# A change to a kernel

A Trainium2 kernel in raw Bass. Each change is traced through the code before it is run; then its result is given, and at the end why.

## The inputs

From the reference program:

~~~python
D_MODEL = 1024
BATCH = 1
SEQ = 256
DEPTH = 2
N_MIXERS = 4
EPS = 1e-6
MACARON_W = 0.5
D_FF = 2816
ROPE_BASE = 10000.0
REL_BUCKETS = 32
REL_MAX_DIST = 128
MLA_HEADS = 16
MLA_Q_RANK = 384
MLA_KV_RANK = 256
MLA_NOPE = 64
MLA_ROPE = 32
MLA_V = 64
MLA_Q_BLOCK = 128
RWKV_HEAD = 64
RWKV_HEADS = D_MODEL // RWKV_HEAD
RWKV_DECAY_LORA = 64
RWKV_A_LORA = 64
RWKV_GATE_LORA = 160
RWKV_GN_EPS = 64e-5
MOBA_HEADS = 16
MOBA_HEAD_DIM = D_MODEL // MOBA_HEADS
MOBA_BLOCK = 256
MOBA_TOPK = 3
MOBA_Q_CHUNK = 32
RET_HEADS = 4
RET_DK = D_MODEL // RET_HEADS
RET_DV = 2 * D_MODEL // RET_HEADS
RET_CHUNK = 128
RET_GN_EPS = 1e-5
DEPTH_2 = 1
CTX_LEN = 256
GRID_W = 64
MIX_WIDTH = D_MODEL
HY_WIDTH = MIX_WIDTH // 2
HG_WIDTH = MIX_WIDTH - HY_WIDTH
HG_HEADS = 4
HG_HEAD_DIM = HG_WIDTH // HG_HEADS
HY_ORDER = 2
HY_SHORT = 3
HY_BANDS = 16
HY_POS_DIM = 2 * HY_BANDS + 1
HY_FILTER_HIDDEN = 64
HY_DECAY_TARGET = 1e-2
HY_FAST_DECAY = 0.3
HY_SLOW_DECAY = 1.5
HY_WINDOW_SHIFT = 0.05
def setup_inputs(seed=0):
    out = dict(first_inputs(seed))
    for name, value in second_inputs(seed + 1).items():
        if name != "x":
            out[name + "_2"] = value
    return out
def setup_inputs(seed=0):
    import zlib
    import numpy as np
    out = dict(_drawn_inputs(seed))
    spreads = {}
    factors = {'mla_q_norm': 4.717,
     'rwkv_wd1': 4.492,
     'rwkv_wd2': 4.583,
     'rwkv_a0': 3.289,
     'rwkv_gn_b': 6.034,
     'ctx_2': 8.0,
     'c_ctx_2': 8.0,
     'norm1_g_2': 2.968,
     'hy_conv_b_2': 6.742,
     'hy_pos_b1_2': 3.593,
     'hy_freq1_2': 8.0,
     'hy_freq2_2': 8.0,
     'hy_norm_g_2': 4.83,
     'hg_lb_2': 6.098,
     'hg_norm_g_2': 6.924,
     'norm2_g_2': 5.123}
    for name, (base, spread) in spreads.items():
        noise = np.random.default_rng([zlib.crc32(name.encode()), seed]).standard_normal(out[name].shape)
        drawn = base * np.exp(spread * noise) if base else spread * noise
        out[name] = jnp.asarray(drawn.astype(out[name].dtype))
    for name, factor in factors.items():
        out[name] = (out[name] * factor).astype(out[name].dtype)
    return out
~~~

## The kernel

This version passes the check below. Parts that the changes do not touch are left out, as marked.

~~~python
from contextlib import ExitStack
import numpy as np
import concourse.bass as bass
from concourse import mybir
P = 128
D = 1024
KT = D // P
T = 256
TT = T // P
FF = 2816
FG = 256
NG = FF // FG
# ... lines 13 to 17 left out
EPS = 1e-6
# ... lines 19 to 32 left out
SEQ_RWKV = 12
# ... lines 34 to 50 left out
VEC, NVEC = layout([
    ("norm_g", 48), ("final_g", 8), ("ada_b", N_MODS), ("q_norm", 3), ("kv_norm", 2),
    ("mu", 48), ("w0", 8), ("a0", 8), ("k_k", 8), ("k_a", 8), ("r_k", 8), ("gn_w", 8), ("gn_b", 8),
# ... lines 54 to 122 left out
    first, last = np.log(1e-2) / 1.5, np.log(1e-2) / 0.3
# ... lines 124 to 149 left out
def lay_out(i):
# ... lines 151 to 159 left out
    put("q_norm", cols(i["mla_q_norm"]))
    put("kv_norm", cols(i["mla_kv_norm"]))
    put("mu", cols(i["rwkv_mu"]))
    for name, key in (("w0", "rwkv_w0"), ("a0", "rwkv_a0"), ("k_k", "rwkv_k_k"), ("k_a", "rwkv_k_a"),
# ... lines 164 to 213 left out
def build(nc, a, out):
    with ExitStack() as ctx:
# ... lines 216 to 218 left out
        def sem(name):
            if name not in sems:
                sems[name] = ctx.enter_context(nc.semaphore(name))
            return sems[name]
# ... lines 223 to 243 left out
        ps = ctx.enter_context(nc.psum_tensor("ps", [P, 8, 512], F32))
        def v(name, i=0, n=1):
            o, _ = VEC[name]
            return vec[:, o + i:o + i + n]
# ... lines 248 to 258 left out
        sil3, hid3 = tiles(sil[:, :]), tiles(hid[:, :])
        ident, ones, blk = k("ident"), k("ones"), k("blk")
        def slot(seq):
            s = seq % NRING
            return ring[:, s * SLOT:(s + 1) * SLOT]
# ... lines 264 to 267 left out
        def half(bank, m):
            return ps[:, bank + m // 2, (m % 2) * T:(m % 2 + 1) * T]
# ... lines 270 to 275 left out
        m_c = tiles(ar(0, 6 * T))
# ... lines 277 to 283 left out
        m_rope = hid3
# ... lines 285 to 289 left out
        r_r, r_k, r_v, r_a = (tiles(ar(6144 + 2048 * n, 2048)) for n in range(4))
        r_w = tiles(ar(14336, 2048))
        r_o = tiles(ar(16384, 2048))
        c_room = [ar(18432 + 512 * n, 512) for n in range(27)] \
            + [buf[:, 512 * n:512 * (n + 1)] for buf in (ar(2048, 2048), hT, sq) for n in range(4)] + [hid[:, :]]
        c_room = [tiles(buf, HD) for buf in c_room]
# ... lines 296 to 303 left out
        c_first = (("ab", r_a, r_x), ("m", r_x, r_a), ("vs", r_v, None), ("ak", r_k, r_x), ("bt", r_a, None), ("rb", r_a, r_r),
# ... lines 305 to 362 left out
        e_xe = tiles(ar(16624, KT * CAP), CAP)
        e_s = ar(20976, 512)
        e_h2 = ar(21488, 512)
        e_hT = tiles(ar(22000, 512), P)
        e_y = ar(22512, 512)
        e_bk = ar(23024, T)
        o_row = e_h
        def e_slot(j):
            j %= E_RING
            if j < NRING:
                return slot(SEQ_MOE + j)
            return (ar(16880, SLOT), ar(16880 + SLOT, SLOT), *(ar(ARENA - n * SLOT, SLOT) for n in (4, 3, 2, 1)),
                    hT[:, :], sq[:, :])[j - NRING]
        CTX_AT = 4
        FILTER_AT, FILTER_STEPS = 3, 7
        assert FILTER_AT + FILTER_STEPS == NG - 1
        block = ctx.enter_context(nc.Block())
        def slot_done(seq):
            if seq < 3:
                return "mla_in", 6
            if seq < 6:
                return "mla_q", 8
            if seq < 8:
                return "mla_kv", 8
# ... lines 387 to 393 stand in the diff
                return "proj_slot", 4 + seq - 28 + 1
            if seq < 48:
                return "b2_unit", B2_LAST[seq - SEQ_B2] + 1
            return "proj_slot", 8 + seq - 48 + 1
        B2_UNITS = []
        for s in range(16):
            what = "hy" if s < 6 else ("q", "i", "zf", "zb", "g")[(s - 6) // 2]
            B2_UNITS.append((s, what, False))
            if what in ("i", "zf", "zb"):
                B2_UNITS.append((s, what, True))
        B2_LAST = [max(u for u, unit in enumerate(B2_UNITS) if unit[0] == s) for s in range(16)]
        @block.sync
        def _(sp):
            head = 2 * P
            def start():
                for dst, src in ((xT[:, :], a["xT"]), (vec[:, :], a["vec"]), (con[:, 0:head], a["con"][:, 0:head])):
                    sp.dma_start(dst, src).then_inc(sem("start_landed"), 16)
            def tables():
                sp.dma_start(con[:, head:], a["con"][:, head:]).then_inc(sem("tables_landed"), 16)
                sp.dma_start(c_rows[:, D:], a["c_rows"][:, D:]).then_inc(sem("tables_landed"), 16)
            def ada_round(r, wait):
                for j in range(NADA):
                    if wait:
                        sp.wait_ge(sem("ada_used"), 4 * r - 3 + j)
# ... lines 418 to 431 left out
            def load(seq):
                if seq >= NRING:
                    name, n = slot_done(seq - NRING)
                    sp.wait_ge(sem(name), n)
                sp.dma_start(slot(seq), a["ring_w"][seq, :, :]).then_inc(sem(f"ring_landed{seq % NRING}"), 16)
            def expert_load(e, j):
                dst = e_slot(j)
                if j < 8:
                    d = sp.dma_start(dst, a["w1"][8 * e + j, :, :])
                elif j < 16:
                    d = sp.dma_start(dst, a["w3"][8 * e + (j - 8), :, :])
                else:
                    d = sp.dma_start(tiles(dst, D), a["w2"][8 * e + (j - 16), :, :, :].rearrange("t p n -> p t n"))
# ... lines 445 to 452 left out
            for seq in range(SEQ_MLA, SEQ_RWKV):
                load(seq)
            ffn(1)
            ffn(2)
            for seq in range(SEQ_RWKV, SEQ_B2):
                load(seq)
# ... lines 459 to 461 left out
            for dst, name in ((big, "big"), (f_win, "win"), (f_pos, "pos_w"), (f_bias.rearrange("p a b -> p (a b)"), "hy_bias")):
                sp.dma_start(dst, a[name]).then_inc(sem("filter_landed"), 16)
            ffn(3, 2)
            for seq in range(SEQ_B2, SEQ_B2 + NRING):
                load(seq)
            sp.wait_ge(sem("filter_done"), 2)
            sp.dma_start(ctx3.rearrange("p a b -> p (a b)"), a["ctxT"]).then_inc(sem("ctx_landed"), 16)
            for seq in range(SEQ_B2 + NRING, SEQ_MOE):
                load(seq)
# ... lines 471 to 495 left out
        def _(pe):
            mm, tr = nc.tensor.matmul, nc.tensor.transpose
            def landed(seq):
                pe.wait_ge(sem(f"ring_landed{seq % NRING}"), 16 * (seq // NRING + 1))
# ... lines 500 to 511 left out
            def ffn(n, ready):
# ... lines 513 to 515 left out
                def group(t, final=False):
# ... lines 517 to 533 left out
                    for ft in range(2):
                        pe.wait_ge(sem("hid_ready"), 2 * t + ft + 1)
                        for m in range(KT):
                            last = mm(acc(m), down3[:, ft, m * P:(m + 1) * P], hid3[:, ft, :],
# ... lines 538 to 552 left out
            def k_outer(out_of, seq0, rhs3, done, kts=range(KT), ready=None):
                for kt in kts:
# ... lines 555 to 558 left out
                    for m in range(KT):
                        last = mm(out_of(m), slot(seq0 + kt // 2)[:, (kt % 2) * D + m * P:(kt % 2) * D + (m + 1) * P],
# ... lines 561 to 566 left out
            def mla():
                for s in range(3):
                    landed(s)
                for m in range(6):
                    for kt in range(KT):
                        if m == 0:
                            h_part(2, kt)
                        last = mm(half(0, m), ring[:, kt * 768 + m * P:kt * 768 + (m + 1) * P], h3[:, kt, :],
                                  start=kt == 0, stop=kt == KT - 1)
                    last.then_inc(sem("mla_in"), 1)
                pe.wait_ge(sem("mla_c"), 4)
                for o, k0, k1 in ((0, 0, 3), (T, 3, 5)):
                    for kt in range(k0, k1):
                        last = mm(ps[:, 3, o:o + T], ones, sq3[:, kt, :], start=kt == k0, stop=kt == k1 - 1)
                last.then_inc(sem("mla_in"), 1)
                pe.wait_ge(sem("mla_normed"), 1)
                for s in range(3, 6):
                    landed(s)
                for h in range(HEADS):
                    for kt in range(3):
                        last = mm(half(0, h), slot(3 + kt)[:, h * P:(h + 1) * P], m_c[:, kt, :],
                                  start=kt == 0, stop=kt == 2)
                    if h % 2:
                        last.then_inc(sem("mla_q"), 1)
                for s in (6, 7):
                    landed(s)
# ... lines 593 to 598 stand in the diff
                    for kt in range(2):
                        last = mm(half(0, i), slot(6 + kt)[:, i * P:(i + 1) * P], m_c[:, 3 + kt, :],
                                  start=kt == 0, stop=kt == 1)
                    if i % 2:
                        last.then_inc(sem("mla_kv"), 1)
                for i in range(4):
                    tt, hb = i // 2, i % 2
                    queries_out(4 + i)
                    for kt in range(2):
                        last = mm(ps[:, 4 + i, :], m_c[:, 3 + kt, tt * P:(tt + 1) * P],
                                  slot(6 + kt)[:, D + hb * 512:D + (hb + 1) * 512], start=kt == 0, stop=kt == 1)
                    last.then_inc(sem("mla_kv"), 1)
                def scores(b):
                    s = 3 * (b % 2)
                    if b == 0:
                        pe.wait_ge(sem("mla_k_nope"), 8)
                        pe.wait_ge(sem("mla_k_rope"), 1)
                        pe.wait_ge(sem("mla_v"), 4)
                    if b >= 2:
                        pe.wait_ge(sem("mla_o"), b - 1)
                    for hh in range(4):
                        h = 4 * b + hh
                        mm(ps[:, s, hh * P:(hh + 1) * P], m_q[0:QK, h, 0:P], m_k[0:QK, h, 0:P], start=True, stop=True)
                        last = mm(half(s + 1, hh), m_q[0:QK, h, P:T], m_k[0:QK, h, :], start=True, stop=True)
                    last.then_inc(sem("mla_scores"), 1)
# ... lines 624 to 659 left out
            def heads(bank, lhs, rhs, start=True, stop=True):
                for kt in range(KT):
                    for r in (slice(0, 64), slice(64, 128)):
                        last = mm(ps[r, bank, kt * HD:(kt + 1) * HD], lhs[r, kt, :], rhs[r, :] if len(rhs.shape) == 2 else rhs[r, kt, :],
                                  start=start and (stop or kt == 0), stop=stop, skip_group_check=True)
                return last
            def blocks(bank, lhs, rhs, to=None):
                for kt in range(KT):
                    for q in range(4) if to is None else (0, 2):
                        r, i, j, o = (q, q % 2, q % 2, q) if to is None else (q, 1, 0, q + 1) if to == "below" else (q + 1, 0, 1, q)
                        r, o = slice(32 * r, 32 * r + 32), slice(32 * o, 32 * o + 32)
                        last = mm(ps[o, bank, kt * HD + 32 * j:kt * HD + 32 * j + 32], lhs[r, kt, 32 * i:32 * i + 32],
                                  rhs[r, kt, 32 * j:32 * j + 32], start=True, stop=True, skip_group_check=True)
                return last
            def rwkv():
                pe.wait_ge(sem("rwkv_mix"), 1)
                landed(12)
                for n, (buf, o) in enumerate(((r_g, 0), (r_b, 64))):
                    pe.wait_ge(sem("rwkv_mix"), n + 1)
                    for kt in range(KT):
                        last = mm(ps[0:64, 6 - n, 0:T], slot(12)[:, kt * P + o:kt * P + o + 64], buf[:, kt, :],
                                  start=kt == 0, stop=kt == KT - 1)
                    last.then_inc(sem("rwkv_low1"), 1)
                pe.wait_ge(sem("rwkv_mix"), 3)
                landed(13)
                for o, w in ((0, P), (P, 32)):
                    for kt in range(KT):
                        last = mm(ps[0:w, 7, 2 * o:2 * o + T], slot(13)[:, kt * 160 + o:kt * 160 + o + w], r_g[:, kt, :],
                                  start=kt == 0, stop=kt == KT - 1)
                last.then_inc(sem("rwkv_low1"), 1)
                pe.wait_ge(sem("rwkv_low"), 1)
                for m in range(KT):
# ... lines 692 to 710 stand in the diff
                k_outer(lambda m: half(0, m), 20, r_g, "rkv_slot")
                pe.wait_ge(sem("rwkv_kk2"), 1)
                for b in range(4):
                    last = mm(ps[:, 4 + b, :], blk, sq[:, b * 512:(b + 1) * 512], start=True, stop=True)
                last.then_inc(sem("rwkv_sums"), 1)
                pe.wait_ge(sem("rwkv_rkv"), 2)
                pe.wait_ge(sem("rwkv_mix"), 6)
                k_outer(lambda m: half(0, m), 24, r_b, "rkv_slot")
                pe.wait_ge(sem("rwkv_prod"), 1)
                for b in range(4):
                    last = mm(ps[:, 4 + b, :], blk, r_t[:, 2 * b:2 * b + 2, :].rearrange("p a b -> p (a b)"),
                              start=True, stop=True)
                last.then_inc(sem("rwkv_sums"), 1)
                pe.wait_ge(sem("rwkv_prep"), 1)
                for p, (name, left, right) in enumerate(c_first):
                    for c in range(NCH):
                        cut = slice(c * CH, (c + 1) * CH)
                        if p >= 2:
                            n = {2: 0, 3: 1, 5: 2, 7: 3}.get(p)
                            if n is None:
                                pe.wait_ge(sem("rw_first_a"), 4 * (0 if p == 4 else 1) + c + 1)
                            else:
                                pe.wait_ge(sem("rw_first_d"), 4 * n + c + 1)
                        heads((4 * p + c) % 8, left[:, :, cut], k("i64") if right is None else right[:, :, cut]) \
# ... lines 735 to 777 left out
                k_outer(acc, 28, r_w, "proj_slot", ready="rwkv_y")
# ... lines 779 to 817 left out
            def b2_in():
                h_part(7, KT - 1)
                for u, (s, what, context) in enumerate(B2_UNITS):
# ... lines 821 to 835 left out
                    w = tiles(slot(SEQ_B2 + s), 256)
# ... lines 837 to 844 left out
            def hgrn():
# ... lines 846 to 848 left out
                for d in range(2):
                    for tt in range(TT):
                        for h in range(HGH):
                            last = tr(ps[:, 2 * d + tt, h * P:(h + 1) * P], x_k[:, d, h, tt * P:(tt + 1) * P], ident)
                        last.then_inc(sem("hg_ctx_t"), 1)
                pe.wait_ge(sem("hg_ctx_kt"), 4)
                for d in range(2):
# ... lines 856 to 859 left out
                    last.then_inc(sem("hg_state"), 1)
# ... lines 861 to 886 left out
                for h in range(HGH):
                    o, e0 = half(2, h), slice(h * P, (h + 1) * P)
# ... lines 889 to 901 left out
                k_outer(lambda m: half(0, m), 48, mix3, "proj_slot", kts=range(0, 4))
# ... lines 903 to 937 left out
            def b2_out():
                pe.wait_ge(sem("hg_mixed"), 1)
                k_outer(lambda m: half(0, m), 48, mix3, "proj_slot", kts=range(4, KT))
            def routing():
# ... lines 942 to 956 left out
                for e in range(NE):
                    mm(half(0, e), ident[0:NE, e:e + 1].to_broadcast([NE, P]), e_row[0:NE, :], start=True, stop=True) \
# ... lines 959 to 965 left out
            def way_back():
                pe.wait_ge(sem("e_select"), 1 + 2 * P // CAP)
                for e in range(NE):
                    if e % 2 == 0 and e >= 4:
                        pe.wait_ge(sem("e_back"), e // 2 - 1)
                    for tt in range(TT):
                        last = mm(half(2, e % 4)[:, tt * P:(tt + 1) * P],
# ... lines 973 to 977 left out
            def experts():
                def expert(e, first=False):
# ... lines 980 to 1013 left out
                    for i in range(4):
                        for nn in range(2):
                            r = slice(64 * nn, 64 * nn + 64)
                            last = mm(half(4, 4 * nn + i), e_y[r, i * P:(i + 1) * P], e_bk[r, :],
# ... lines 1018 to 1055 left out
        def _(act):
            f = nc.scalar.activation
            def copy(dst, src):
                return f(dst, src, ACT.Copy)
# ... lines 1060 to 1062 left out
            def root(buf):
                n_root[0] += 1
                act.wait_ge(sem("root_in"), n_root[0])
                f(buf, buf, ACT.Sqrt).then_inc(sem("root_out"), 1)
            n_shift = [0]
            def norm(i, ready, src=x3, dst=h3, shift=None):
# ... lines 1069 to 1074 left out
                root(rstd[:, :])
                if shift is not None:
                    for m in range(KT):
                        act.wait_ge(sem("h_scaled"), KT * n_shift[0] + m + 1)
                        f(dst[:, m, :], dst[:, m, :], ACT.Identity, bias=shift[:, m:m + 1]).then_inc(sem("h_ready"), 1)
# ... lines 1080 to 1090 left out
            def mla():
                for b in range(3):
                    act.wait_ge(sem("mla_in"), 2 * b + 2)
                    copy(m_c[:, 2 * b:2 * b + 2, :], ps[:, b, :].rearrange("p (h t) -> p h t", t=T)).then_inc(sem("mla_c"), 1)
                act.wait_ge(sem("mla_c"), 3)
                act.wait_ge(sem("norm_sum"), 2)
                f(sq3[:, 0:5, :], m_c[:, 0:5, :], ACT.Square).then_inc(sem("mla_c"), 1)
                root(m_rope)
# ... lines 1099 to 1107 left out
                def exponentials(b):
# ... lines 1109 to 1112 left out
                    for hh in range(4):
                        f(m_p0[b % 2][:, hh, :], ps[:, s, hh * P:(hh + 1) * P], ACT.Exp, bias=st[:, 8 + hh:9 + hh],
                          scale=QK ** -0.5, accum_out=st[:, 16 + hh:17 + hh]).then_inc(sem("mla_exp"), 1)
                        f(m_p1[b % 2][:, hh, :], half(s + 1, hh), ACT.Exp, bias=st[:, 12 + hh:13 + hh],
                          scale=QK ** -0.5, accum_out=st[:, 20 + hh:21 + hh]).then_inc(sem("mla_exp"), 1)
                def copies(b):
                    s = 3 * (b % 2)
                    act.wait_ge(sem("mla_turned"), b + 1)
                    copy(m_t0, two(ps[:, 6:8, :])).then_inc(sem("mla_t0"), 1)
                    act.wait_ge(sem("mla_pv"), b + 1)
                    copy(m_o[:, 2 * b:2 * b + 2, :], ps[:, s + 1, :].rearrange("p (h t) -> p h t", t=T)) \
                        .then_inc(sem("mla_o"), 1)
                for b in (0, 2):
                    exponentials(b)
                    exponentials(b + 1)
                    copies(b)
                    copies(b + 1)
            def heads(bank):
                return tiles(ps[:, bank, :], HD)
            def rwkv():
                act.wait_ge(sem("rwkv_low1"), 1)
                f(hid3[0:64, 0, :], ps[0:64, 6, 0:T], ACT.Tanh).then_inc(sem("rwkv_low"), 1)
                act.wait_ge(sem("rwkv_low1"), 2)
                copy(hid3[0:64, 1, :], ps[0:64, 5, 0:T]).then_inc(sem("rwkv_low"), 1)
                act.wait_ge(sem("rwkv_low1"), 3)
# ... lines 1138 to 1147 stand in the diff
                act.wait_ge(sem("rkv_slot"), 4)
                copy(r_k, two(ps[:, 4:8, :]))
                act.wait_ge(sem("rwkv_mix"), 6)
                for m in range(KT):
                    last = f(r_x[:, m, :], half(4, m), ACT.Copy, scale=v("k_k", m))
                last.then_inc(sem("rwkv_rkv"), 1)
                act.wait_ge(sem("rwkv_rkv"), 1)
                f(sq3, r_x, ACT.Square).then_inc(sem("rwkv_kk2"), 1)
                act.wait_ge(sem("rwkv_G"), 1)
                f(r_dec, r_e1[:, :, CH - 1::CH], ACT.Exp)
                f(r_e2, r_e1, ACT.Exp, scale=-1.0).then_inc(sem("rwkv_E"), 1)
                act.wait_ge(sem("rwkv_Gp"), 1)
                f(r_e3, r_w, ACT.Exp).then_inc(sem("rwkv_E"), 1)
                act.wait_ge(sem("rwkv_E"), 2)
                f(r_e1, r_e1, ACT.Exp).then_inc(sem("rwkv_E"), 1)
                act.wait_ge(sem("rkv_slot"), 8)
                copy(r_r, two(ps[:, 0:4, :])).then_inc(sem("rwkv_rkv"), 1)
                root(sq3)
                act.wait_ge(sem("rkv_slot"), 12)
                copy(r_v, two(ps[:, 0:4, :])).then_inc(sem("rwkv_rkv"), 1)
                for p, (name, left, right) in enumerate(c_first):
                    if right is None:
                        for c in range(NCH):
                            act.wait_ge(sem("rw_first"), 4 * p + c + 1)
                            copy({"vs": c_vs, "bt": c_bt, "kt": c_kt}[name][c], heads((4 * p + c) % 8)).then_inc(sem("rw_first_a"), 1)
# ... lines 1173 to 1175 left out
                for c in range(NCH + 1):
# ... lines 1177 to 1181 left out
                    if c > 0:
                        root(c_st[c - 1][:, 8:16])
                        act.wait_ge(sem("rw_out"), c)
                        copy(r_w[:, :, (c - 1) * CH:c * CH], heads(5 + (c - 1) % 2)).then_inc(sem("rw_y"), 1)
# ... lines 1186 to 1199 left out
            def b2_in():
                for u, (s, what, context) in enumerate(B2_UNITS):
# ... lines 1202 to 1217 left out
                    else:
                        d = 0 if what == "zf" else 1
                        last = f((x_f if context else g_f)[:, d, 2 * j:2 * j + 2, :], src2, ACT.Sigmoid)
                    last.then_inc(sem("b2_evac"), 1)
            def hgrn():
                for i in range(4):
                    act.wait_ge(sem("hg_ctx_t"), i + 1)
                    copy(x_kt[:, i // 2, i % 2, :], ps[:, i, :]).then_inc(sem("hg_ctx_kt"), 1)
                act.wait_ge(sem("hg_state"), 2)
# ... lines 1227 to 1234 left out
                root(g_F[:, 1])
            def hyena_step(u):
                if u == HY_CONV:
                    act.wait_ge(sem("b2_evac"), HY_CONV)
                    for m in range(12):
                        f(y_c[:, m, :], hy_p[:, m, :], ACT.Identity, scale=v("conv_w", 12 + m), bias=v("conv_b", m)) \
# ... lines 1241 to 1245 left out
                elif u == HY_NORM:
# ... lines 1247 to 1250 left out
                    root(small[:, 208:210])
# ... lines 1252 to 1305 left out
            hyena_back()
            hgrn()
            norm(9, 8, shift=mods[:, 144 + 24:144 + 32])
            routing()
            experts()
            norm(10, 9)
            act.wait_ge(sem("row_turned"), 1)
            copy(o_row, ps[:, 0:4, :].rearrange("p (t b) c -> p t (b c)", t=TT)).then_inc(sem("row_ready"), 1)
        @block.gpsimd
        def _(pool):
            nc.gpsimd.memset(zeros[:, :], 0.0).then_inc(sem("zeros"), 1)
            pool.wait_ge(sem("h_ready"), 5 * KT)
            for c in range(NCH):
                for buf in (c_t[c], c_tt[c]):
                    nc.gpsimd.tensor_copy(buf, bcm(k("i64"), KT)).then_inc(sem("rw_ident"), 1)
        @block.vector
        def _(dve):
            n_order = [0]
            def done(ins):
                n_order[0] += 1
                ins.then_inc(sem("dve_order"), 1)
                dve.wait_ge(sem("dve_order"), n_order[0])
            tt_, ts, stt, cp = (nc.vector.tensor_tensor, nc.vector.tensor_scalar, nc.vector.scalar_tensor_tensor,
                                nc.vector.tensor_copy)
            red = nc.vector.tensor_reduce
# ... lines 1331 to 1340 stand in the diff
                inverse_root(ts(rstd[:, :], norm_sums(i), 1.0 / D, EPS, ALU.mult, ALU.add), rstd[:, :])
                for m in range(KT):
                    stt(out=dst[:, m, :], in0=src[:, m, :], scalar=scale[:, m:m + 1], in1=rstd[:, :], op0=ALU.mult, op1=ALU.mult) \
                        .then_inc(sem(name), 1)
            def scale_of(at, g, src=mods, to=0):
                done(stt(out=coef[:, to:to + 8], in0=src[:, at:at + 8], scalar=1.0, in1=g, op0=ALU.add, op1=ALU.mult))
            def gate_of(at, factor):
                done(ts(coef[:, 8:16], mods[:, at:at + 8], factor, None, ALU.mult))
            n_residual = [0]
            def residual(src=None, end=None):
                for m in range(KT):
                    if end and m in (0, 2, 4):
                        dve.wait_ge(sem("out_part"), 3 * n_residual[0] + m // 2 + 1)
                    elif end and m == 6:
                        dve.wait_ge(sem(end[0]), end[1])
                    stt(out=x3[:, m, :], in0=acc(m) if src is None else src(m), scalar=coef[:, 8 + m:9 + m],
                        in1=x3[:, m, :], op0=ALU.mult, op1=ALU.add).then_inc(sem("x_ready"), 1)
                n_residual[0] += 1
            def ada_round(r, row, context=False, junk=sq):
                def dot(w, which, col, out_at, buf, done_sem):
                    nc.vector.tensor_tensor_reduce(buf[:, out_at * D:(out_at + 1) * D], w, c_rows[:, which * D:(which + 1) * D],
                                                   1.0, 0.0, ALU.mult, ALU.add, dots[:, col:col + 1]).then_inc(sem(done_sem), 1)
                dve.wait_ge(sem("ada_kept"), r)
                for j in range(NADA):
                    dve.wait_ge(sem(f"ada_landed{j}"), 16 * r + 16)
# ... lines 1366 to 1380 left out
            def hidden(t):
                for ft in range(2):
                    dve.wait_ge(sem("silu_ready"), 2 * t + ft + 1)
                    tt_(hid3[:, ft, :], sil3[:, ft, :], ps[:, ft, T:2 * T], ALU.mult).then_inc(sem("hid_ready"), 1)
# ... lines 1385 to 1389 left out
                        dve.wait_ge(sem("c_ready"), 2)
                        for t in range(t0 + lo, t0 + hi):
                            hidden(t)
                            ada_round(t + ADA_FIRST, row, True)
                        continue
                    with dve.Fori(t0 + lo, t0 + hi) as t:
                        hidden(t)
                        if row is not None:
                            ada_round(t + ADA_FIRST, row)
                if n == 1:
                    hidden(t0 + NG - 1)
                if n == 3:
                    for i in range(FILTER_STEPS):
                        filter_step(i)
                        hidden(t0 + FILTER_AT + i)
                    with dve.Fori(t0 + FILTER_AT + FILTER_STEPS, t0 + NG) as t:
                        hidden(t)
                residual(end=("down_used", NG * (n + 1) + 1))
            def ada_bias(lo, hi, kept):
                dve.wait_ge(sem("ada_kept"), kept)
                done(tt_(mods[:, lo:hi], mods[:, lo:hi], v("ada_b", lo, hi - lo), ALU.add))
            def mixed(n, src=None):
                residual(src, ("proj_slot", 4 * n + 4))
            def mla():
# ... lines 1414 to 1426 stand in the diff
                done(tt_(m_k[64:96, 0, :], m_k[64:96, 0, :], m_rope[64:96, 0, :], ALU.add))
                cp(m_k[64:96, 1:HEADS, :], bcm(m_k[64:96, 0, :], HEADS - 1)).then_inc(sem("mla_k_rope"), 1)
                for b in range(8):
                    dve.wait_ge(sem("mla_q"), b + 1)
                    q, src = m_q[:, 2 * b:2 * b + 2, :], ps[:, b, :].rearrange("p (h t) -> p h t", t=T)
                    done(tt_(q[64:96], src[64:96], bcm(rope[64:96, :], 2), ALU.mult))
                    done(tt_(m_rope[64:96], src[96:128], bcm(rope[96:128, :], 2), ALU.mult))
                    tt_(q[64:96], q[64:96], m_rope[64:96], ALU.add).then_inc(sem("mla_q_rope"), 1)
                    dve.wait_ge(sem("mla_q_rope"), b + 1)
                for i in range(4):
                    dve.wait_ge(sem("mla_kv"), 5 + i)
                    cp(m_v[:, i // 2, (i % 2) * 512:(i % 2 + 1) * 512], ps[:, 4 + i, :]).then_inc(sem("mla_v"), 1)
                def bank_of(b):
                    return 3 * (b % 2), m_st[:, 32 * (b % 2):32 * (b % 2) + 32]
                def maxima(b):
                    s, st = bank_of(b)
                    s0, s1 = ps[:, s, :].rearrange("p (h t) -> p h t", t=P), two(ps[:, s + 1:s + 3, :])
                    dve.wait_ge(sem("mla_scores"), b + 1)
                    done(tt_(s0, s0, bcm(k("causal"), 4), ALU.add))
                    done(tt_(s1[:, :, P:T], s1[:, :, P:T], bcm(k("causal"), 4), ALU.add))
                    done(red(st[:, 0:4], s0, AXX, ALU.max))
                    done(red(st[:, 4:8], s1, AXX, ALU.max))
                    ts(st[:, 8:16], st[:, 0:8], -(QK ** -0.5), None, ALU.mult).then_inc(sem("mla_max"), 1)
                def normalised(b):
# ... lines 1451 to 1453 left out
                    done(nc.vector.reciprocal(st[:, 24:32], st[:, 16:24]))
# ... lines 1455 to 1463 left out
            def heads(bank):
                return tiles(ps[:, bank, :], HD)
            def rwkv():
# ... lines 1467 to 1469 left out
                done(ts(r_x[:, :, 0:1], h3[:, :, 0:1], -1.0, None, ALU.mult))
                def mix(n):
                    part = (3, 4, 5, 1, 0, 2)[n]
                    dst = r_b if n % 2 else r_g
                    if n in (2, 3):
                        dve.wait_ge(sem("rwkv_low1"), n - 1)
                    elif n == 4:
                        dve.wait_ge(sem("rwkv_low1"), 3)
                    elif n == 5:
                        dve.wait_ge(sem("rkv_slot"), 4)
                    for m in range(KT):
                        last = stt(out=dst[:, m, :], in0=r_x[:, m, :], scalar=v("mu", 8 * part + m), in1=h3[:, m, :],
# ... lines 1482 to 1485 left out
                dve.wait_ge(sem("rwkv_sig"), 2)
                done(ts(r_w, r_w, -float(np.exp(-0.5)), None, ALU.mult))
                for m in range(KT):
                    last = nc.vector.tensor_tensor_scan(r_e1[:, m, :], k("keep"), r_w[:, m, :], 0.0, ALU.mult, ALU.add)
                last.then_inc(sem("rwkv_G"), 1)
                dve.wait_ge(sem("rwkv_G"), 1)
                tt_(r_w, r_e1, r_w, ALU.subtract).then_inc(sem("rwkv_Gp"), 1)
                for m in range(KT):
                    last = ts(r_t[:, m, :], r_a[:, m, :], -1.0, v("k_a", m), ALU.add, ALU.mult)
# ... lines 1495 to 1497 left out
                done(stt(out=r_k, in0=r_t, scalar=1.0, in1=r_k, op0=ALU.add, op1=ALU.mult))
                dve.wait_ge(sem("rwkv_sums"), 1)
                n_root[0] += 1
                ts(sq3, two(ps[:, 4:8, :]), 1e-24, None, ALU.max).then_inc(sem("root_in"), 1)
                dve.wait_ge(sem("rwkv_rkv"), 2)
                for m in range(KT):
                    last = stt(out=r_t[:, m, :], in0=r_r[:, m, :], scalar=v("r_k", m), in1=r_k[:, m, :],
# ... lines 1505 to 1507 left out
                nc.vector.reciprocal(sq3, sq3)
# ... lines 1509 to 1513 left out
                done(tt_(r_a, r_a, r_x, ALU.mult))
                stt(out=r_x, in0=r_x, scalar=-1.0, in1=r_e3, op0=ALU.mult, op1=ALU.mult)
                tt_(r_a, r_a, r_e2, ALU.mult)
# ... lines 1517 to 1523 left out
                for p, (name, left, right) in enumerate(c_first):
                    if right is not None:
                        for c in range(NCH):
# ... lines 1527 to 1533 left out
                            else:
                                dst = {"ab": c_ab, "ak": c_ak, "rb": c_rb, "rk": c_rk}[name][c]
                                tt_(dst, src, bcm(k("before" if name in ("ab", "ak") else "upto"), KT), ALU.mult) \
# ... lines 1537 to 1545 left out
                for c in range(NCH):
# ... lines 1547 to 1556 left out
                    done(ts(st[:, 0:8], st[:, 0:8], 1.0 / HD, None, ALU.mult))
# ... lines 1558 to 1560 left out
                    inverse_root(ts(st[:, 8:16], st[:, 8:16], 1.0 / HD, GN_EPS, ALU.mult, ALU.add), st[:, 8:16])
                    tt_(c_ab[c], mid, bc(st[:, 8:16], HD), ALU.mult).then_inc(sem("rw_yb"), 1)
                for m in range(KT):
                    last = ts(r_b[:, m, :], r_b[:, m, :], v("gn_b", m), None, ALU.add)
# ... lines 1565 to 1567 left out
                for m in range(KT + 1):
                    if m < KT:
                        stt(out=r_w[:, m, :], in0=r_w[:, m, :], scalar=v("gn_w", m), in1=r_b[:, m, :], op0=ALU.mult,
                            op1=ALU.add).then_inc(sem("dve_order"), 1)
                    if m > 0:
                        dve.wait_ge(sem("dve_order"), before + m)
                        tt_(r_w[:, m - 1, :], r_w[:, m - 1, :], r_o[:, m - 1, :], ALU.mult).then_inc(sem("rwkv_y"), 1)
                n_order[0] += KT
            def filter_step(i):
                if i == 0:
# ... lines 1578 to 1583 left out
                    done(nc.vector.reciprocal(small[:, 184:192], small[:, 184:192]))
                    done(tt_(small[:, 192:200], small[:, 168:176], small[:, 184:192], ALU.mult))
                    done(ts(small[:, 200:208], small[:, 192:200], -1.0, 1.0, ALU.mult, ALU.add))
                if i < 2:
# ... lines 1588 to 1594 left out
                    done(ts(arg, ps[0:64, 6 + i, 0:T], v(b)[0:64], v(fr)[0:64], ALU.add, ALU.mult))
                    done(ts(turns, arg, 1.0 / (2 * np.pi), magic, ALU.mult, ALU.add))
                    done(ts(turns, turns, magic, None, ALU.subtract))
                    for part in (c1, c2, c3):
                        done(stt(out=arg, in0=turns, scalar=-part, in1=arg, op0=ALU.mult, op1=ALU.add))
                    ts(arg, arg, 3.1415925, -3.1415925, ALU.min, ALU.max).then_inc(sem("filter_arg"), 1)
# ... lines 1601 to 1606 left out
                else:
                    for o in range(2):
                        dve.wait_ge(sem("filter_l1"), o + 1)
                        done(ts(f_rn[:, o, :], ps[:, 6 + o, :], EPS, None, ALU.add))
                        done(nc.vector.reciprocal(f_rn[:, o, :], f_rn[:, o, :]))
# ... lines 1612 to 1615 left out
            def filter_end(o):
# ... lines 1617 to 1619 left out
                rn, bias = f_rn[:, o, :], f_bias[:, o, :]
                tt_(f_A[o], ps[:, 2:4, :], bcm(rn, 2), ALU.mult)
                done(tt_(f_D[o], ps[:, 6, :], rn, ALU.mult))
                tt_(f_A[o], f_A[o], bcm(bias, 2), ALU.add)
                tt_(f_D[o], f_D[o], bias, ALU.add)
                tt_(f_B[o], ps[:, 4:6, :], bcm(rn, 2), ALU.mult).then_inc(sem("filter_done"), 1)
            def gates(f_, k_):
                for d in range(2):
                    for h in range(HGH):
                        i = 4 * d + h
                        last = ts(f_[:, d, h, :], f_[:, d, h, :], small[:, 200 + i:201 + i], small[:, 192 + i:193 + i],
                                  ALU.mult, ALU.add)
                done(last)
                done(ts(k_, f_, -1.0, 1.0, ALU.mult, ALU.add))
            def hgrn():
                dve.wait_ge(sem("b2_evac"), len(B2_UNITS))
                done(nc.vector.memset(rstd[:, :], 0.0))
                gates(x_f, x_k)
                done(nc.vector.memset(x_E[:, 0, :, T - 1:T], 1.0))
                done(nc.vector.memset(x_E[:, 1, :, 0:1], 1.0))
                for h in range(HGH):
                    nc.vector.tensor_tensor_scan(x_E[:, 0, h, 0:T - 1][:, ::-1], x_f[:, 0, h, 1:T][:, ::-1], rstd[:, 0:T - 1],
                                                 1.0, ALU.mult, ALU.add)
                    last = nc.vector.tensor_tensor_scan(x_E[:, 1, h, 1:T], x_f[:, 1, h, 0:T - 1], rstd[:, 0:T - 1],
                                                        1.0, ALU.mult, ALU.add)
                done(last)
                tt_(x_k, x_k, x_E, ALU.mult).then_inc(sem("hg_gates"), 1)
# ... lines 1647 to 1655 stand in the diff
                        if lev >= 1:
                            dve.wait_ge(sem("hg_level"), lev + 1)
                        for d in range(2):
                            late, early = (1, 0) if d == 0 else (0, 1)
                            def cut(ap, side):
                                return ap.rearrange("p h (b s t) -> p (h b) s t", s=2, t=hb)[:, :, side, :]
                            tt_(cut(g_Q[:, d], late), cut(g_q, late), cut(g_F[:, d], late), ALU.mult)
                            last = tt_(cut(g_K[:, d], early), cut(g_k[:, d], early), cut(g_E[:, d], early), ALU.mult)
                        last.then_inc(sem("hg_scaled"), 1)
                        dve.wait_ge(sem("hg_scaled"), lev + 1)
                        for d in range(2):
                            late, early = (1, 0) if d == 0 else (0, 1)
                            end = hb - 1 if d == 0 else 0
                            edge_l = cut(g_F[:, d], late)[:, :, end:end + 1].to_broadcast([P, HGH * T // (2 * hb), hb])
                            edge_e = cut(g_F[:, d], early)[:, :, end:end + 1].to_broadcast([P, HGH * T // (2 * hb), hb])
                            done(tt_(cut(g_E[:, d], early), cut(g_E[:, d], early), edge_l, ALU.mult))
                            done(tt_(cut(g_F[:, d], late), cut(g_F[:, d], late), edge_e, ALU.mult))
                    else:
                        dve.wait_ge(sem("hg_cross"), 1)
                        for d in range(2):
                            last = tt_(g_Q[:, d], g_q, g_F[:, d], ALU.mult)
                        last.then_inc(sem("hg_scaled"), 1)
                    if lev <= NLEV:
                        dve.wait_ge(sem("hg_level"), lev + 1)
# ... lines 1680 to 1690 left out
                inverse_root(ts(r, two(ps[:, 4:6, :]), 1.0 / P, EPS, ALU.mult, ALU.add), r)
                done(stt(out=o, in0=o, scalar=v("hg_norm_g"), in1=r, op0=ALU.mult, op1=ALU.mult))
                tt_(mix3[:, 4:8, :], o, g_g, ALU.mult).then_inc(sem("hg_mixed"), 1)
            def hyena():
                rows = T // GRID
                for m in range(12):
# ... lines 1697 to 1699 left out
                    done(stt(out=y[:, :, 1:GRID], in0=p_[:, :, 0:GRID - 1], scalar=v("conv_w", m), in1=y[:, :, 1:GRID],
                             op0=ALU.mult, op1=ALU.add))
                    last = stt(out=y[:, :, 0:GRID - 1], in0=p_[:, :, 1:GRID], scalar=v("conv_w", 24 + m),
# ... lines 1703 to 1722 left out
                inverse_root(ts(small[:, 208:210], small[:, 208:210], 1.0 / HYW, EPS, ALU.mult, ALU.add), small[:, 208:210])
# ... lines 1724 to 1728 left out
            def routing():
# ... lines 1730 to 1735 left out
                done(nc.vector.reciprocal(e_st[:, 4:6], e_st[:, 2:4]))
# ... lines 1737 to 1742 left out
                for e in range(NE):
# ... lines 1744 to 1746 left out
                    for tt in range(TT):
                        cmp = e_cmp[:, 4 * (e % 2) + 2 * tt:4 * (e % 2) + 2 * tt + 2, :]
                        stt(out=cmp[:, 0, :], in0=half(0, e), scalar=e_aff[:, tt, e:e + 1], in1=unit, op0=ALU.is_gt,
                            op1=ALU.mult, accum_out=e_rank[:, tt, e:e + 1])
                        last = stt(out=cmp[:, 1, :], in0=half(0, e), scalar=e_aff[:, tt, e:e + 1], in1=e_early[:, tt, :],
# ... lines 1752 to 1840 left out
            mixed(2, lambda m: half(0, m))
# ... lines 1842 to 1847 left out
            residual(lambda m: half(4, m))
# ... lines 1849 to 1864 left out
~~~

## The check

Each version is built for the chip and then run in the instruction-level simulator with its race detector on. The run must end, and the outputs must be finite and agree with the reference within bounds. A version can fail by a data race, a semaphore race, a deadlock, NaN or inf, wrong values, a read of memory that it has not written, or a refusal by the build. The simulator fills memory that was never written with NaN and refuses most reads of bytes that still belong to an earlier tile. The race detector takes semaphore waits and drains, with what follows from them, as order. Queue order serves between TensorE's matmuls and transposes, except in the row-tile case below; on another engine it does not order a compute instruction's write after an earlier compute instruction's read, whatever the distance. It also counts as data races, when nothing orders them, two engines on one PSUM bank and 32-partition quadrant, reads included; two matmuls from different row tiles of one tiling mode into one bank and quadrant; and two Pool instructions in which different Q7 cores both read or both write the same 16 partitions, the cores being counted from each operand's start partition. A wait on an engine's compute instruction covers its earlier compute instructions. Most reads of SBUF or PSUM bytes last written under another tensor's name are refused, padding included.

## Change 1, to the kernel above

~~~diff
--- before.py
+++ after.py
@@ -387,7 +387,7 @@
             if seq < SEQ_RWKV:
                 return "proj_slot", seq - 8 + 1
             if seq < 16:
-                return "rwkv_low2", 3
+                return (("rwkv_low2", 1), ("rwkv_low1", 3), ("rwkv_low2", 3), ("rwkv_low2", 3))[seq - SEQ_RWKV]
             if seq < 28:
                 return "rkv_slot", seq - 16 + 1
             if seq < SEQ_B2:
@@ -593,6 +593,7 @@
                 def queries_out(bank):
                     pe.wait_ge(sem("mla_q_nope"), bank + 1)
                     pe.wait_ge(sem("mla_q_rope"), bank + 1)
+                pe.wait_ge(sem("mla_normed"), 2)
                 for i in range(8):
                     if i % 2 == 0:
                         queries_out(i // 2)
@@ -692,19 +693,18 @@
                     last = mm(half(0, m), slot(12)[0:64, D + m * P:D + (m + 1) * P], hid3[0:64, 0, :], start=True, stop=True)
                 last.then_inc(sem("rwkv_low2"), 1)
                 landed(14)
-                pe.wait_ge(sem("rwkv_low"), 2)
-                pe.wait_ge(sem("rwkv_sig"), 1)
+                pe.wait_ge(sem("rwkv_low"), 3)
                 for m in range(KT):
-                    last = mm(half(0, m), slot(14)[0:64, m * P:(m + 1) * P], hid3[0:64, 1, :], start=True, stop=True)
+                    last = mm(half(4, m), slot(14)[0:64, m * P:(m + 1) * P], hid3[0:64, 1, :], start=True, stop=True)
                 last.then_inc(sem("rwkv_low2"), 1)
                 landed(15)
-                pe.wait_ge(sem("rwkv_low"), 3)
-                pe.wait_ge(sem("rwkv_sig"), 2)
+                pe.wait_ge(sem("rwkv_sig"), 1)
                 for m in range(KT):
                     mm(half(0, m), slot(14)[:, D + m * P:D + (m + 1) * P], sil3[:, 0, :], start=True, stop=False)
                     last = mm(half(0, m), slot(15)[:, m * P:(m + 1) * P], sil3[:, 1, :], start=False, stop=True)
                 last.then_inc(sem("rwkv_low2"), 1)
                 pe.wait_ge(sem("rwkv_mix"), 4)
+                pe.wait_ge(sem("rwkv_sig"), 2)
                 k_outer(lambda m: half(4, m), 16, r_b, "rkv_slot")
                 pe.wait_ge(sem("rwkv_sig"), 3)
                 pe.wait_ge(sem("rwkv_mix"), 5)
@@ -1138,10 +1138,10 @@
                 act.wait_ge(sem("zeros"), 2)
                 f(sil3[0:32, 1, :], ps[0:32, 7, T:2 * T], ACT.Sigmoid)
                 f(sil3[:, 0, :], ps[:, 7, 0:T], ACT.Sigmoid).then_inc(sem("rwkv_low"), 1)
-                for n, (dst, bias) in enumerate(((r_w, "w0"), (r_a, "a0"))):
+                for n, (dst, bias, bank) in enumerate(((r_w, "w0", 0), (r_a, "a0", 4))):
                     act.wait_ge(sem("rwkv_low2"), n + 1)
                     for m in range(KT):
-                        last = f(dst[:, m, :], half(0, m), ACT.Sigmoid, bias=v(bias, m))
+                        last = f(dst[:, m, :], half(bank, m), ACT.Sigmoid, bias=v(bias, m))
                     last.then_inc(sem("rwkv_sig"), 1)
                 act.wait_ge(sem("rwkv_low2"), 3)
                 copy(r_o, two(ps[:, 0:4, :])).then_inc(sem("rwkv_sig"), 1)
@@ -1331,10 +1331,12 @@
             def two(ap):
                 return ap.rearrange("p b (h t) -> p (b h) t", t=T)
             n_root = [0]
-            def inverse_root(ins, buf):
+            def root(ins):
                 n_root[0] += 1
                 ins.then_inc(sem("root_in"), 1)
                 dve.wait_ge(sem("root_out"), n_root[0])
+            def inverse_root(ins, buf):
+                root(ins)
                 done(nc.vector.reciprocal(buf, buf))
             def norm(i, src, dst, scale, name="h_scaled"):
                 dve.wait_ge(sem("norm_sum"), i + 1)
@@ -1414,13 +1416,14 @@
                 dve.wait_ge(sem("mla_in"), 7)
                 r2 = m_rope
                 done(ts(r2[:, 0, :], ps[:, 3, 0:T], 1.0 / 384, EPS, ALU.mult, ALU.add))
-                inverse_root(ts(r2[:, 1, :], ps[:, 3, T:2 * T], 1.0 / 256, EPS, ALU.mult, ALU.add), r2)
-                for m in range(5):
-                    g = v("q_norm", m) if m < 3 else v("kv_norm", m - 3)
-                    last = stt(out=m_c[:, m, :], in0=m_c[:, m, :], scalar=g, in1=r2[:, 0 if m < 3 else 1, :],
-                               op0=ALU.mult, op1=ALU.mult)
-                last.then_inc(sem("mla_normed"), 1)
-                dve.wait_ge(sem("mla_normed"), 1)
+                root(ts(r2[:, 1, :], ps[:, 3, T:2 * T], 1.0 / 256, EPS, ALU.mult, ALU.add))
+                for n, (name, m0, m1) in enumerate((("q_norm", 0, 3), ("kv_norm", 3, 5))):
+                    done(nc.vector.reciprocal(r2[:, n, :], r2[:, n, :]))
+                    for m in range(m0, m1):
+                        last = stt(out=m_c[:, m, :], in0=m_c[:, m, :], scalar=v(name, m - m0), in1=r2[:, n, :],
+                                   op0=ALU.mult, op1=ALU.mult)
+                    last.then_inc(sem("mla_normed"), 1)
+                dve.wait_ge(sem("mla_normed"), 2)
                 rope = k("rope")
                 done(tt_(m_k[64:96, 0, :], m_c[64:96, 5, :], rope[64:96, :], ALU.mult))
                 done(tt_(m_rope[64:96, 0, :], m_c[96:128, 5, :], rope[96:128, :], ALU.mult))
@@ -1647,9 +1650,10 @@
                 gates(g_f, g_k)
                 ts(g_q, g_q, float(P) ** -0.5, None, ALU.mult).then_inc(sem("hg_gates"), 1)
                 dve.wait_ge(sem("hg_gates"), 2)
-                dve.wait_ge(sem("hg_state"), 2)
+                dve.wait_ge(sem("hg_ctx_t"), 4)
                 cp(g_F, g_f)
                 done(nc.vector.memset(g_E, 1.0))
+                dve.wait_ge(sem("hg_state"), 2)
                 for lev in range(NLEV + 2):
                     hb = 1 << lev
                     if lev <= NLEV:
~~~

### Trace

1. The diff, in order.
 - `slot_done`: seqs 12 to 15 now return ("rwkv_low2", 1), ("rwkv_low1", 3), ("rwkv_low2", 3), ("rwkv_low2", 3).
 - PE `mla`: new wait `mla_normed` 2 before the kv products.
 - PE `rwkv`: the second low-rank product moves from banks 0-3 to banks 4-7, and the waits on `rwkv_low` and `rwkv_sig` are redistributed.
 - ACT `rwkv`: r_w is read from bank 0 up, r_a from bank 4 up.
 - DVE: helper `root(ins)` is split out of `inverse_root`.
 - DVE `mla`: reciprocal and scaling are split in two, each incrementing `mla_normed`.
 - DVE `hgrn`: the copy to g_F and the memset of g_E wait for `hg_ctx_t` 4, and the `hg_state` 2 wait comes after them.

2. Ring release. SEQ_RWKV is 12, so `seq - SEQ_RWKV` runs 0, 1, 2, 3 and stays inside the tuple.
 - Slot 12 is read by both first low1 products (columns below D) and by the first low2 product (`D + m * P`). The latter's last matmul raises `rwkv_low2` to 1, and PE issues it after the others.
 - Slot 13 is read only in the third low1 product, whose last matmul raises `rwkv_low1` to 3.
 - Slot 14 is read by low2 products two and three (`m * P`, then `D + m * P`), and slot 15 by the third. Both are held until 3.
 - Could a reload overwrite a live slot? Each count sits on the last printed reader. TensorE matmuls complete in program order, as the Trainium skill's TensorE page states, so the count covers the earlier ones.
 - Could SP stall forever? `rwkv_low2` 1 and `rwkv_low1` 3 come before the old count of 3 on PE, so the loads wait for less than before.

3. DVE `mla`. `done(ts(r2[:, 0, :] ...))`, then `root(ts(r2[:, 1, :] ...))` raises `root_in` and waits for `root_out`. ACT's `root(m_rope)` takes the square root of both halves.
 - n=0: the reciprocal of r2[:, 0] is awaited by `done`; stt for m=0, 1, 2 uses g = q_norm 0..2; the inc makes `mla_normed` 1.
 - n=1: the reciprocal of r2[:, 1] is awaited; stt for m=3, 4 uses kv_norm 0, 1; the inc makes it 2.
 - Gains and divisors match the old loop.
 - Is r2[:, 1] touched while the stts of n=0 are in flight? Those read r2[:, 0], so the bytes are disjoint.
 - The later write `m_rope[64:96, 0, :]` overwrites bytes the stts read. The wait for `mla_normed` 2 stands before it and covers all five.
 - `n_root` still rises once per root, matching ACT's counter, and `inverse_root` keeps its inc, wait and reciprocal. The new name `root` is local to the vector block; ACT's is another closure.

4. PE `mla`. With `mla_normed` 1 the query products read `m_c[:, kt, :]` for kt 0..2, which n=0 finished. DVE meanwhile writes m_c[:, 3:5], so there is no overlap.
 - Query banks run from `half(0, 0)` to `half(0, 15)`, banks 0 to 7. Bank 3 held the sums. DVE's two reads of it precede `root`, and `mla_normed` 1 covers them.
 - Banks 0-2 were copied out by ACT before `mla_c` 4, on which PE waited.
 - The kv products read `m_c[:, 3 + kt]` for kt 0, 1, and both product loops stand after the new wait for 2.
 - Can that wait hang? DVE reaches 2 without needing `mla_q`, and its first `mla_q` wait comes later. Both increments come from DVE alone, in order, so no second engine can meet the waits.

5. Low-rank products, banks. Low1 writes bank 6 (n=0), bank 5 (n=1) and bank 7 (columns 0:T and T:2T). ACT evacuates them with Tanh (`rwkv_low` 1), copy (2), and two Sigmoids of which the last raises 3.
 - Product two now writes `half(4, m)`, banks 4-7. Would it hit ACT still reading bank 5, 6 or 7? `pe.wait_ge(sem("rwkv_low"), 3)` stands before it; the unsignalled `f(sil3[0:32, 1, :], ...)` is earlier on ACT and is covered too.
 - Bank 4 had no low1 output. Readers from the preceding residual and norm lie before the mix that PE awaited.

6. Products and evacuation, run by hand.
 - Product 1: banks 0-3, `rwkv_low2` 1; ACT reads `half(0, m)` into r_w and raises `rwkv_sig` to 1.
 - Product 2: banks 4-7, `rwkv_low2` 2; ACT reads `half(4, m)` into r_a with a0 and raises 2. It can overlap ACT's read of banks 0-3, which are other banks.
 - Product 3: banks 0-3 after `rwkv_sig` 1, so r_w has been read. It needs sil3, covered by `rwkv_low` 3. Meanwhile ACT may read banks 4-7.
 - `two(ps[:, 0:4, :])` into r_o waits for `rwkv_low2` 3 and raises `rwkv_sig` 3.
 - `k_outer` on banks 4-7 follows the wait for `rwkv_sig` 2, hence r_a has been read. The next `k_outer` on banks 0-3 follows `rwkv_sig` 3.
 - Is an accumulation spoiled by a start flag? In product 3 each m opens and closes before the neighbour half opens, so a cleared bank harms no open group.

7. Row tiles: product two contracts over partitions 0-63, as product one does, both from row 0. No pair from different row tiles arises. The output is fp32 into PSUM, M=128, N=256, which is legal. DVE's `rwkv_sig` 2 wait before scaling r_w still means that both r_w and r_a are done.

8. `hgrn`. Before, `hg_state` 2 preceded `cp(g_F, g_f)` and the memset of g_E; now only `hg_ctx_t` 4 does. That wait covers PE's four transposes of x_k, so g_F or g_E placed over x_k is safe. x_f and x_E are read only by DVE and PE work that printed waits already close: `hg_gates` 2 covers DVE's own.
 - Between `hg_ctx_t` 4 and `hg_state` 2, ACT writes x_kt and PE's state products read it together with the context values. If g_F or g_E lay over those, there would be a race. The weaker wait also no longer implies that ACT has finished its copies to x_kt.
 - The layout lines for these buffers are left out, so this stays undecided. The chosen count, the last transpose, fits buffers laid over x_k.
 - g_Q and g_K are first written inside the level loop, after `hg_state` 2. `done` on the memset covers the copy to g_F as well. `hg_ctx_t` rises four times, on PE only, and none of that depends on g_F, so no cycle forms.

9. Weighing. The printed lines close the ring, MLA and RWKV changes. The riskiest new access with full evidence is product two into banks 5-7, closed by the wait for `rwkv_low` 3. The remaining exposure is a possible overlap of g_F or g_E with x_kt or the context values, which would be a data race. Nothing printed shows one, so a pass is forecast.

Verdict before the run: it passes the check (chance of passing: 80 in 100).

### Result

The version passed the check.

## Why change 1 passed

A near version deadlocked:

~~~text
DeadlockException: Deadlock detected!
simulate(): machine quiescent with 37 timeline(s) still parked — deadlock:
  core 0 I-150: parked on SemWait { wait: SyncWait { sync_type: semaphore, id: 120, ant_name: Some("mla_kv"), wait_mode: sem_ge_imm, wait_value: Some(8), wait_reg: None }, receive_overhead_ns: 0 }
  core 0 I-6691: parked on SemWait { wait: SyncWait { sync_type: semaphore, id: 120, ant_name: Some("mla_kv"), wait_mode: sem_ge_imm, wait_value: Some(1), wait_reg: None }, receive_overhead_ns: 8 }
[cut]
~~~

From that version to this one:

~~~diff
--- before.py
+++ after.py
@@ -1332,8 +1332,10 @@
                 return ap.rearrange("p b (h t) -> p (b h) t", t=T)
             n_root = [0]
-            def inverse_root(ins, buf):
+            def root(ins):
                 n_root[0] += 1
                 ins.then_inc(sem("root_in"), 1)
                 dve.wait_ge(sem("root_out"), n_root[0])
+            def inverse_root(ins, buf):
+                root(ins)
                 done(nc.vector.reciprocal(buf, buf))
             def norm(i, src, dst, scale, name="h_scaled"):
@@ -1415,11 +1417,12 @@
                 r2 = m_rope
                 done(ts(r2[:, 0, :], ps[:, 3, 0:T], 1.0 / 384, EPS, ALU.mult, ALU.add))
-                inverse_root(ts(r2[:, 1, :], ps[:, 3, T:2 * T], 1.0 / 256, EPS, ALU.mult, ALU.add), r2)
-                for m in range(5):
-                    g = v("q_norm", m) if m < 3 else v("kv_norm", m - 3)
-                    last = stt(out=m_c[:, m, :], in0=m_c[:, m, :], scalar=g, in1=r2[:, 0 if m < 3 else 1, :],
-                               op0=ALU.mult, op1=ALU.mult)
-                last.then_inc(sem("mla_normed"), 1)
-                dve.wait_ge(sem("mla_normed"), 1)
+                root(ts(r2[:, 1, :], ps[:, 3, T:2 * T], 1.0 / 256, EPS, ALU.mult, ALU.add))
+                for n, (name, m0, m1) in enumerate((("q_norm", 0, 3), ("kv_norm", 3, 5))):
+                    done(nc.vector.reciprocal(r2[:, n, :], r2[:, n, :]))
+                    for m in range(m0, m1):
+                        last = stt(out=m_c[:, m, :], in0=m_c[:, m, :], scalar=v(name, m - m0), in1=r2[:, n, :],
+                                   op0=ALU.mult, op1=ALU.mult)
+                    last.then_inc(sem("mla_normed"), 1)
+                dve.wait_ge(sem("mla_normed"), 2)
                 rope = k("rope")
                 done(tt_(m_k[64:96, 0, :], m_c[64:96, 5, :], rope[64:96, :], ALU.mult))
~~~

The change puts `pe.wait_ge(sem("mla_normed"), 2)` between the query and the key/value products. It holds because DVE now supplies both counts. The loop `for n, (name, m0, m1) in enumerate(...)` raises the semaphore once after `m_c` tiles 0 to 2 and once after tiles 3 and 4, and reaches its first `mla_q` wait only afterwards.

The near version had one `last.then_inc(sem("mla_normed"), 1)`, after a single loop over five tiles. If PE there already had the wait for 2, which the diff between the versions does not touch, the count stopped at 1. PE never issued the products that raise `mla_kv`. The message fits: two waits are parked on `mla_kv`, for 8 and for 1. The 8 is likely the sync queue's ring wait from `slot_done` (`"mla_kv", 8`); the reader waiting for 1 stands in lines left out. The message, as cut, does not show the PE wait itself.

The rule comes from the code and the message: a wait above the total of its increments never ends. The split also keeps order: queries read `m_c` 0 to 2 at count 1, key/value products read 3 and 4 at count 2, and DVE waits for 2 before it overwrites `m_rope`.

The trace in hindsight. The forecast was right. Step 4 decided it, with step 3's count: two increments from DVE, reached without any `mla_q` wait, against PE's wait for 2. The near run confirms that this was the place that could hang.

Step 8 speaks of PE's four transposes of `x_k`; the code issues one per head in each of four groups, and `hg_ctx_t` rises once per group, so the count of 4 still covers them all. Step 5 rests on left-out lines for the earlier readers of banks 4 to 7. Step 8 rests on the unprinted buffer layout for `g_F` and `g_E`, and its sentence about `x_f` and `x_E` is partly assumed. The simulator pass with its race detector settles the overlap doubt for the check: no unordered access was reported there. Chip behaviour was not run.

To carry over. When a wait is raised to a higher count to split one producer stage in two, count the producer's increments and check that it reaches the last one without waiting on work behind the new wait.
